# Sample-token attention: key halves interleaved across partitions, loads moved to the GpSimd DMA queue and products to VectorE

A Trainium2 kernel in Tile, reviewed for correctness before it was run.

## The reference

~~~python
import math
import jax, jax.numpy as jnp
from jax import lax
import numpy as np
D_MODEL = 1024
BATCH = 1
SEQ = 1024
DEPTH = 1
DEC_BATCH = 8
DEC_SEQ = 4
PAST_LEN = 2048
PAGE_SIZE = 128
D_CONV = 512
CONV_WIDTH = 31
HEAD_DIM = 64
HEADS_PER_GROUP = 4
GROUPS = ((128, 1), (512, 4), (2048, 16))
N_ATT_HEADS = HEADS_PER_GROUP * len(GROUPS)
D_ATT = N_ATT_HEADS * HEAD_DIM
D_ATT_OUT = HEADS_PER_GROUP * HEAD_DIM
D_FF = ((8 * D_MODEL + 3 * 256 - 1) // (3 * 256)) * 256
D_PLE = 256
BLK = 128
N_IN = 2 * D_CONV + 3 * D_ATT + 2 * D_MODEL
EPS = 1e-6
NEG_INF = -1e30
kernel_name = "hybrid_conformer_dilated_attn_decode_step"
def _rms_norm(x, g):
    xf = x.astype(jnp.float32)
    y = xf * lax.rsqrt(jnp.mean(xf * xf, axis=-1, keepdims=True) + EPS)
    return (y * g.astype(jnp.float32)).astype(x.dtype)
def _layer_norm(x, g, b):
    xf = x.astype(jnp.float32)
    mu = jnp.mean(xf, axis=-1, keepdims=True)
    xc = xf - mu
    y = xc * lax.rsqrt(jnp.mean(xc * xc, axis=-1, keepdims=True) + EPS)
    return (y * g.astype(jnp.float32) + b.astype(jnp.float32)).astype(x.dtype)
def _alibi_slopes():
    return 2.0 ** (-8.0 * (jnp.arange(N_ATT_HEADS, dtype=jnp.float32) + 1.0) / N_ATT_HEADS)
def _dilated_prompt(q, k, v, slopes, window, dil):
    B, S, H, Dh = q.shape
    span = dil * BLK
    S_pad = -(-S // span) * span
    nb = S_pad // span
    pad = ((0, 0), (0, S_pad - S), (0, 0), (0, 0))
    def split(a):
        return jnp.pad(a, pad).reshape(B, nb, BLK, dil, H, Dh)
    def with_prev(a):
        prev = jnp.pad(a, ((0, 0), (1, 0), (0, 0), (0, 0), (0, 0), (0, 0)))[:, :-1]
        return jnp.concatenate([prev, a], axis=2)
    qb = split(q)
    kk = with_prev(split(k))
    vv = with_prev(split(v))
    s = jnp.einsum('bnqrhd,bnkrhd->bnrhqk', qb, kk,
                   preferred_element_type=jnp.float32) * (1.0 / math.sqrt(Dh))
    qi = jnp.arange(BLK)[:, None]
    ki = jnp.arange(2 * BLK)[None, :]
    dist = qi + BLK - ki
    band = (dist >= 0) & (dist <= window // dil)
    first = (jnp.arange(nb)[:, None, None] > 0) | (ki >= BLK)
    mask = band[None] & first
    bias = -slopes[:, None, None] * (dist * dil).astype(jnp.float32)[None]
    s = jnp.where(mask[None, :, None, None], s + bias[None, None, None], NEG_INF)
    m = jnp.max(s, axis=-1, keepdims=True)
    p = jnp.exp(s - m)
    l = jnp.sum(p, axis=-1, keepdims=True)
    p = p / l
    o = jnp.einsum('bnrhqk,bnkrhd->bnqrhd', p, vv.astype(jnp.float32))
    o = o.reshape(B, S_pad, H, Dh)[:, :S]
    lse = (m + jnp.log(l))[..., 0]
    lse = jnp.transpose(lse, (0, 1, 4, 2, 3)).reshape(B, S_pad, H)[:, :S]
    return o, lse
def _dilated_sample(q, k_all, v_all, slopes, window, dil, L):
    T = q.shape[1]
    Dh = q.shape[-1]
    j = jnp.arange(window // dil + 1)
    idx = L + jnp.arange(T)[:, None] - j[None, :] * dil
    valid = idx >= 0
    idx_c = jnp.maximum(idx, 0)
    kg = k_all[:, idx_c]
    vg = v_all[:, idx_c]
    s = jnp.einsum('bthd,btjhd->bhtj', q, kg,
                   preferred_element_type=jnp.float32) * (1.0 / math.sqrt(Dh))
    bias = -slopes[:, None, None] * (j * dil).astype(jnp.float32)[None, None, :]
    s = jnp.where(valid[None, None], s + bias[None], NEG_INF)
    m = jnp.max(s, axis=-1, keepdims=True)
    p = jnp.exp(s - m)
    l = jnp.sum(p, axis=-1, keepdims=True)
    p = p / l
    o = jnp.einsum('bhtj,btjhd->bthd', p, vg.astype(jnp.float32))
    lse = jnp.transpose((m + jnp.log(l))[..., 0], (0, 2, 1))
    return o, lse
def _mixer(h, conv_buf, kv_bufs, w_in, w_dw, b_dw, ln_g, ln_b, w_conv_out, w_att_out, w_out):
    B, S, _ = h.shape
    z = h @ w_in
    o_q = 2 * D_CONV
    o_k = o_q + D_ATT
    o_v = o_k + D_ATT
    o_g = o_v + D_ATT
    u = z[..., :D_CONV] * jax.nn.sigmoid(z[..., D_CONV:o_q])
    q = z[..., o_q:o_k].reshape(B, S, N_ATT_HEADS, HEAD_DIM)
    k = z[..., o_k:o_v].reshape(B, S, N_ATT_HEADS, HEAD_DIM)
    v = z[..., o_v:o_g].reshape(B, S, N_ATT_HEADS, HEAD_DIM)
    gate_c = jax.nn.sigmoid(z[..., o_g:o_g + D_MODEL])
    gate_a = jax.nn.sigmoid(z[..., o_g + D_MODEL:])
    if conv_buf is None:
        conv_buf = jnp.zeros((B, CONV_WIDTH - 1, D_CONV), u.dtype)
    xin = jnp.concatenate([conv_buf.astype(u.dtype), u], axis=1)
    new_conv = xin[:, -(CONV_WIDTH - 1):]
    c = lax.conv_general_dilated(xin, w_dw[:, None, :], (1,), 'VALID',
                                 dimension_numbers=('NWC', 'WIO', 'NWC'),
                                 feature_group_count=D_CONV) + b_dw
    c = jax.nn.silu(_layer_norm(c, ln_g, ln_b))
    y_conv = c @ w_conv_out
    slopes = _alibi_slopes()
    outs, lses, new_kv = [], [], []
    for g, (window, dil) in enumerate(GROUPS):
        hs = slice(g * HEADS_PER_GROUP, (g + 1) * HEADS_PER_GROUP)
        qg, kg, vg = q[:, :, hs], k[:, :, hs], v[:, :, hs]
        kv_new = jnp.stack([kg, vg], axis=2)
        if kv_bufs is None:
            o, lse = _dilated_prompt(qg, kg, vg, slopes[hs], window, dil)
            new_kv.append(kv_new[:, -min(window, S):])
        else:
            buf = kv_bufs[g].astype(kv_new.dtype)
            L = buf.shape[1]
            kv_all = jnp.concatenate([buf, kv_new], axis=1)
            o, lse = _dilated_sample(qg, kv_all[:, :, 0], kv_all[:, :, 1], slopes[hs], window, dil, L)
            new_kv.append(kv_all[:, -L:])
        outs.append(o)
        lses.append(lse)
    wts = jax.nn.softmax(jnp.stack(lses, axis=0), axis=0)
    o = jnp.sum(wts[..., None] * jnp.stack(outs, axis=0), axis=0)
    y_att = o.reshape(B, S, D_ATT_OUT).astype(h.dtype) @ w_att_out
    mix = (gate_c * y_conv + gate_a * y_att) @ w_out
    return mix, new_conv, new_kv
def _layer(x, p, conv_buf, kv_bufs, g_mix, w_in, w_dw, b_dw, ln_g, ln_b, w_conv_out, w_att_out,
           w_out, g_ffn, w_ffn_gate, w_ffn_up, w_ffn_down, g_ple, w_ple_gate, w_ple):
    mix, new_conv, new_kv = _mixer(_rms_norm(x, g_mix), conv_buf, kv_bufs, w_in, w_dw, b_dw,
                                   ln_g, ln_b, w_conv_out, w_att_out, w_out)
    x = x + mix
    hf = _rms_norm(x, g_ffn)
    x = x + (jax.nn.silu(hf @ w_ffn_gate) * (hf @ w_ffn_up)) @ w_ffn_down
    x = x + jax.nn.sigmoid(_rms_norm(x, g_ple) @ w_ple_gate) * (p.astype(x.dtype) @ w_ple)
    return x, new_conv, new_kv
def setup_inputs(seed: int = 0) -> dict:
    key = jax.random.key(seed)
    ks = iter(jax.random.split(key, 40))
    f32 = jnp.float32
    def nrm(shape, scale):
        return jax.random.normal(next(ks), shape, f32) * scale
    def gain(shape):
        return 1.0 + 0.01 * jax.random.normal(next(ks), shape, f32)
    d = {}
    d["x_prompt"] = nrm((BATCH, SEQ, D_MODEL), 1.0)
    d["x_sample"] = nrm((DEC_BATCH, DEC_SEQ, D_MODEL), 1.0)
    d["state_conv"] = nrm((DEPTH, DEC_BATCH, CONV_WIDTH - 1, D_CONV), 0.5)
    for g, (window, _) in enumerate(GROUPS):
        d["cache_kv_g%d" % g] = nrm((DEPTH, DEC_BATCH, min(window, PAST_LEN), 2, HEADS_PER_GROUP, HEAD_DIM), 1.0)
    d["p_prompt"] = nrm((DEPTH, BATCH, SEQ, D_PLE), 1.0)
    d["p_sample"] = nrm((DEPTH, DEC_BATCH, DEC_SEQ, D_PLE), 1.0)
    d["g_mix"] = gain((DEPTH, D_MODEL))
    d["w_in"] = nrm((DEPTH, D_MODEL, N_IN), D_MODEL ** -0.5)
    d["w_dw"] = nrm((DEPTH, CONV_WIDTH, D_CONV), CONV_WIDTH ** -0.5)
    d["b_dw"] = nrm((DEPTH, D_CONV), 0.01)
    d["ln_g"] = gain((DEPTH, D_CONV))
    d["ln_b"] = nrm((DEPTH, D_CONV), 0.01)
    d["w_conv_out"] = nrm((DEPTH, D_CONV, D_MODEL), D_CONV ** -0.5)
    d["w_att_out"] = nrm((DEPTH, D_ATT_OUT, D_MODEL), D_ATT_OUT ** -0.5)
    d["w_out"] = nrm((DEPTH, D_MODEL, D_MODEL), D_MODEL ** -0.5)
    d["g_ffn"] = gain((DEPTH, D_MODEL))
    d["w_ffn_gate"] = nrm((DEPTH, D_MODEL, D_FF), D_MODEL ** -0.5)
    d["w_ffn_up"] = nrm((DEPTH, D_MODEL, D_FF), D_MODEL ** -0.5)
    d["w_ffn_down"] = nrm((DEPTH, D_FF, D_MODEL), D_FF ** -0.5)
    d["g_ple"] = gain((DEPTH, D_MODEL))
    d["w_ple_gate"] = nrm((DEPTH, D_MODEL, D_MODEL), D_MODEL ** -0.5)
    d["w_ple"] = nrm((DEPTH, D_PLE, D_MODEL), D_PLE ** -0.5)
    d["g_final"] = gain((D_MODEL,))
    return d
def reference(x_prompt, x_sample, state_conv, cache_kv_g0, cache_kv_g1, cache_kv_g2, p_prompt, p_sample,
              g_mix, w_in, w_dw, b_dw, ln_g, ln_b, w_conv_out, w_att_out, w_out, g_ffn, w_ffn_gate,
              w_ffn_up, w_ffn_down, g_ple, w_ple_gate, w_ple, g_final):
    xp, xs = x_prompt, x_sample
    conv_p, conv_s = [], []
    kv_p = [[], [], []]
    kv_s = [[], [], []]
    for i in range(DEPTH):
        lw = (g_mix[i], w_in[i], w_dw[i], b_dw[i], ln_g[i], ln_b[i], w_conv_out[i], w_att_out[i],
              w_out[i], g_ffn[i], w_ffn_gate[i], w_ffn_up[i], w_ffn_down[i], g_ple[i], w_ple_gate[i], w_ple[i])
        xp, ncp, nkvp = _layer(xp, p_prompt[i], None, None, *lw)
        xs, ncs, nkvs = _layer(xs, p_sample[i], state_conv[i],
                               (cache_kv_g0[i], cache_kv_g1[i], cache_kv_g2[i]), *lw)
        conv_p.append(ncp)
        conv_s.append(ncs)
        for g in range(len(GROUPS)):
            kv_p[g].append(nkvp[g])
            kv_s[g].append(nkvs[g])
    y_prompt = _rms_norm(xp, g_final)
    y_sample = _rms_norm(xs, g_final)
    return (y_prompt, y_sample, jnp.stack(conv_p), jnp.stack(conv_s),
            jnp.stack(kv_p[0]), jnp.stack(kv_s[0]), jnp.stack(kv_p[1]), jnp.stack(kv_s[1]),
            jnp.stack(kv_p[2]), jnp.stack(kv_s[2]))
_first_inputs = setup_inputs
def setup_inputs(seed=0):
    import zlib
    import numpy as np
    out = dict(_first_inputs(seed))
    spreads = {}
    factors = {}
    for name, (base, spread) in spreads.items():
        noise = np.random.default_rng([zlib.crc32(name.encode()), seed]).standard_normal(out[name].shape)
        drawn = base * np.exp(spread * noise) if base else spread * noise
        out[name] = __import__('jax').numpy.asarray(drawn.astype(out[name].dtype))
    for name, factor in factors.items():
        out[name] = (out[name] * factor).astype(out[name].dtype)
    return out
_narrow_inputs = setup_inputs
def setup_inputs(seed=0):
    out = dict(_narrow_inputs(seed))
    wider = {'g_mix': 6.36,
     'b_dw': 9.5,
     'ln_g': 12.0,
     'ln_b': 12.0,
     'g_ffn': 9.85,
     'g_ple': 12.0,
     'g_final': 6.41}
    for name, times in wider.items():
        mean = out[name].mean()
        out[name] = (mean + times * (out[name] - mean)).astype(out[name].dtype)
    return out
_drawn_inputs = setup_inputs
def setup_inputs(seed=0):
    import zlib
    import numpy as np
    out = dict(_drawn_inputs(seed))
    spreads = {}
    factors = {'g_ple': 2.901}
    for name, (base, spread) in spreads.items():
        noise = np.random.default_rng([zlib.crc32(name.encode()), seed]).standard_normal(out[name].shape)
        drawn = base * np.exp(spread * noise) if base else spread * noise
        out[name] = __import__('jax').numpy.asarray(drawn.astype(out[name].dtype))
    for name, factor in factors.items():
        out[name] = (out[name] * factor).astype(out[name].dtype)
    return out
~~~

## The kernel before

This version passed the check below.

Parts that the change does not touch are left out, as marked.

~~~python
import math
from collections import deque
from contextlib import ExitStack
import concourse.bass as bass
import concourse.tile as tile
from concourse import mybir
from concourse._compat import with_exitstack
F32 = mybir.dt.float32
F32R = mybir.dt.float32r
I32 = mybir.dt.int32
AF = mybir.ActivationFunctionType
OP = mybir.AluOpType
AX = mybir.AxisListType.X
PSUM = bass.MemoryType.PSUM
DRAM = bass.MemoryType.DRAM
D = 1024
DC = 512
TP = 1024
T = 1056
NCH = 3
C = 352
CP = (352, 352, 320)
KD = 8
FT = 22
F_CHUNKS = (6, 6, 5, 5)
EPS = 1e-6
NEG = -1e30
DIL = (1, 4, 16)
NB = (8, 8, 8)
SOFF = (0, 132, 261, 390)
V_MIX, V_FFN, V_PLE, V_FIN, V_BDW, V_LNG, V_LNB, V_WDW = 0, 8, 16, 24, 32, 36, 40, 44
V_N = V_WDW + 4 * 31
PRIO = 300
PACE = 5
Q = 264
NS = 2
KEPT = (2, 3, 4, 5, 6)
@with_exitstack
def hybrid_layer(ctx: ExitStack, tc: tile.TileContext, I, O):
    nc = tc.nc
    te, ve, ac, gp, sy = nc.tensor, nc.vector, nc.scalar, nc.gpsimd, nc.sync
    def pool(name, **kw):
        return tc.tile_pool(name=name, bufs=1, reuse_waits="tile", **kw)
    consts = ctx.enter_context(pool("consts"))
    dram = ctx.enter_context(tc.tile_pool(name="dram", bufs=1, space=DRAM))
# ... lines 46 to 48 left out
    psx = ctx.enter_context(tc.tile_pool(name="psx", bufs=2, space=PSUM, reuse_waits="tile"))
    ident = consts.tile([128, 128], F32, name="ident")
    ones = consts.tile([128, 128], F32, name="ones")
    vec = consts.tile([128, V_N], F32, name="vec")
# ... lines 53 to 60 left out
    for i in range(FT):
        order += [(I["w_fg"][i], 8, "pair"), (I["w_fu"][i], 8, "pair")]
    for fc, nf in enumerate(F_CHUNKS):
        order += [(I["w_fd"][fc, i, :, :nf], nf) for i in range(8)]
# ... lines 65 to 70 left out
    def stage():
        if order:
            src, n, *kind = order.popleft()
            st = wp.tile([128, 8, 128], F32, name="wst", tag="wst", bufs=2)
            sy.dma_start(st[:, :n, :], src)
            staged.append((st, n, *kind))
    def prepare():
        if staged and "pair" not in staged[0]:
            st, n, *kind = staged.popleft()
            p, b = (keep[0], len(KEPT)) if kind else (wp, 2)
            hi = p.tile([128, 8, 128], F32R, name="whi", tag="whi", bufs=b)
            lo = p.tile([128, 8, 128], F32R, name="wlo", tag="wlo", bufs=b)
            with tc.high_priority(offset=PRIO):
                last_act[0] = ac.activation(hi[:, :n, :], st[:, :n, :], AF.Copy)
                ve.tensor_tensor(lo[:, :n, :], st[:, :n, :], hi[:, :n, :].bitcast(F32), op=OP.subtract)
# ... lines 86 to 93 left out
    def mm3(ps, w, ks, rhs):
        hi, lo = w
        n = len(ks)
        for i, (k, (rh, rl)) in enumerate(zip(ks, rhs)):
            te.matmul(ps, hi[:, k, :], rh, start=(i == 0), stop=False)
            te.matmul(ps, hi[:, k, :], rl, start=False, stop=False)
            te.matmul(ps, lo[:, k, :], rh, start=False, stop=(i == n - 1))
    STEPS = ("M1", "M5", "M6", "M3", "M7", "M2", "M4")
    def pair_parts(px, n_pairs):
        tags = ((wp, "whi"), (wp, "wlo"), (px, "wx"))
        count = [0]
        def part(x, k):
            p, tag = tags[count[0] % 3]
            count[0] += 1
            t = p.tile([128, 2, k, 128], F32R, name="wq", tag=tag, bufs=2)
# ... lines 109 to 111 left out
        def total(a, b, op, k):
            t = px.tile([128, k, 128], F32, name="ws", tag="ws", bufs=3)
# ... lines 114 to 138 left out
    class Parts:
        def __init__(self, px, n_pairs, ahead=5):
            self.it, self.ahead, self.made = pair_parts(px, n_pairs), ahead, deque()
        def make(self):
            with tc.high_priority(offset=PRIO):
                f = next(self.it, None)
                if f:
# ... lines 146 to 153 left out
    def mm_part(ps, w, h, start, k):
        for i in range(k):
            te.matmul(ps, w[:, 0, i], h[:, 0, i], start=start and i == 0, stop=False, skip_group_check=True)
            te.matmul(ps, w[:, 0, i], h[:, 1, i], start=False, stop=False, skip_group_check=True)
            te.matmul(ps, w[:, 1, i], h[:, 0, i], start=False, stop=i == k - 1, skip_group_check=True)
    def split(hi, lo, x):
        ac.activation(hi, x, AF.Copy)
# ... lines 161 to 165 left out
    def pace(n=1):
        for _ in range(n):
            if copies and last_act[0] is not None:
                dst, src = copies.popleft()
                with tc.issue_after(last_act[0].ins):
                    ac.dma_start(dst, src)
    for nm, rows in (("kg1", 128), ("vg1", 128), ("kg2", 128), ("vg2", 128)):
        for q in range(4):
            copies.append((O["o_" + nm][32 * q:32 * q + 32], I[nm][32 * q:32 * q + 32, 1:, :]))
    for nm in ("kg0", "vg0"):
        copies.append((O["o_" + nm], I[nm][0:32, 4:, :]))
    for b in range(8):
        for q in range(4):
# ... lines 179 to 185 left out
    def misc():
        return psx.tile([128, 512], F32, name="misc", tag="misc")
    J3 = (0, 128, 224)
    def rstd_cols(p, sqs, n=float(D)):
        w = 3 * len(sqs)
        ps = misc()
        for i, sq in enumerate(sqs):
            sq = sq if isinstance(sq, list) else [sq]
            for j, o in enumerate(J3):
                for n_, s_ in enumerate(sq):
                    te.matmul(ps[:, 3 * i + j:3 * i + j + 1], s_[:, o:o + 128], ones[:, 0:1],
                              start=n_ == 0, stop=n_ == len(sq) - 1)
        t = p.tile([128, 3, 9], F32, name="nv", tag="nv", bufs=2)
# ... lines 199 to 208 left out
    def rstd_rows(cols, i=0):
        ps = misc()
        for j, o in enumerate(J3):
            te.transpose(ps[:, o:o + 128], cols[:, 3 * i + j:3 * i + j + 1].to_broadcast([128, 128]), ident)
        return ps[:, :C]
    def rstd(p, sq):
        return rstd_rows(rstd_cols(p, [sq]))
    def new_h():
        hi = hp.tile([128, KD, C], F32R, name="hhi", tag="hhi", bufs=3)
        lo = hp.tile([128, KD, C], F32R, name="hlo", tag="hlo", bufs=3)
# ... lines 219 to 223 left out
    ple_d = dram.tile([128, KD, T], F32, name="pled")
    gc_d = [dram.tile([128, T], F32, name=f"gcd{m}") for m in range(KD)]
    ga_d = [dram.tile([128, 2, T], F32, name=f"gad{m}") for m in range(KD)]
    x_d = [dram.tile([128, T], F32, name=f"xd{m}") for m in range(KD)]
    mid_d = [dram.tile([128, T], F32, name=f"midd{f}") for f in range(FT)]
    c_d = [dram.tile([128, 4, C], F32, name=f"cd{c}") for c in range(NCH)]
    scr = [[dram.tile([3, 32, 128], F32, name=f"scr{i}{g}") for g in range(3)] for i in range(2)]
    evs = ExitStack()
    ev = evs.enter_context(pool("ev"))
    def et_tile():
        return ev.tile([128, T], F32, name="et", tag="et", bufs=2)
    p1 = ExitStack()
    mm1 = p1.enter_context(tc.tile_pool(name="mm1", bufs=6, space=PSUM, reuse_waits="tile"))
    def mmtile(p):
        return p.tile([128, 512], F32, name="mm", tag="mm")
    p0 = ExitStack()
    xp = p0.enter_context(pool("x"))
    pin = xp.tile([128, NCH, 2, C], F32, name="pin")
    phl = xp.tile([128, 2, NCH, 2, C], F32R, name="phl")
# ... lines 243 to 245 left out
    for c in range(NCH):
        x = xp.tile([128, KD, C], F32, name="x", tag="x", bufs=3)
# ... lines 248 to 252 left out
    sy.dma_start(vec, I["vec"])
    sy.dma_start(ident, I["ident"])
    for c in range(1, NCH):
        sy.dma_start(pin[:, c], I["p"][c])
# ... lines 257 to 261 left out
    def squares(c):
        x = xt[c]
        sqs = []
        for q in range(4):
            sq = xp.tile([128, 2, C], F32, name="sq", tag="sq", bufs=8)
# ... lines 267 to 271 left out
        else:
            gp.tensor_tensor(sqs[0], sqs[0], sqs[1], op=OP.add)
            ve.tensor_tensor(sqs[2], sqs[2], sqs[3], op=OP.add)
            ve.tensor_tensor(sqs[0], sqs[0], sqs[2], op=OP.add)
# ... lines 276 to 278 left out
    def scale(c, r):
        x = xt[c]
        hT[c] = hi, lo = new_h()
        for k in range(KD):
            ve.scalar_tensor_tensor(x[:, k], x[:, k], vcol(V_MIX + k), r, op0=OP.mult, op1=OP.mult)
            ac.activation(hi[:, k], x[:, k], AF.Copy)
            (gp if k % 2 else ve).tensor_tensor(lo[:, k], x[:, k], hi[:, k].bitcast(F32), op=OP.subtract)
    def ple_tiles(m0, w):
        ets = [xp.tile([128, T], F32, name="pe", tag="pe", bufs=5) for _ in range(4)]
# ... lines 288 to 293 left out
        for m in range(4):
            sy.dma_start(ple_d[:, m0 + m], ets[m])
    with tc.high_priority(offset=PRIO):
        cols = [rstd_cols(xp, [squares(0)]), rstd_cols(xp, [squares(c) for c in (1, 2)])]
        scale(0, rstd_rows(cols[0]))
    for c in range(1, NCH):
        ac.activation(phl[:, 0, c], pin[:, c], AF.Copy)
        gp.tensor_tensor(phl[:, 1, c], pin[:, c], phl[:, 0, c].bitcast(F32), op=OP.subtract)
    ple_tiles(0, wple)
    with tc.high_priority(offset=PRIO):
        for c in (1, 2):
            scale(c, rstd_rows(cols[1], c - 1))
    ple_tiles(4, slab())
    p0.close()
    def proj(evac, psp):
        w = slab()
        for c in range(NCH):
            ps = mmtile(psp)
            mm3(ps[:, :C], w, range(KD), pairs(hT[c]))
            with tc.high_priority(offset=PRIO):
                evac(c, ps)
        if psp is mm1:
# ... lines 316 to 318 left out
    acc = up.tile([128, 4, T], F32, name="acc")
    U = up.tile([128, 4, 30 + TP], F32, name="U")
    Us = up.tile([128, 4, 8, 34], F32, name="Us")
    win = up.tile([128, 32, 31], F32, name="win")
    ve.memset(U[:, :, 0:30], 0.0)
    sy.dma_start(Us, I["state"])
    def conv_ops(ct):
        w0 = V_WDW + 31 * ct
        def first():
            ve.tensor_scalar(acc[:, ct, :TP], U[:, ct, :TP], vcol(w0), vcol(V_BDW + ct),
                             op0=OP.mult, op1=OP.add)
        bg.append(first)
        def tap(j):
            def f():
# ... lines 333 to 337 left out
        def samp():
            u = Us[:, ct]
            src = bass.AP(tensor=u.tensor, offset=u.offset, ap=[u.ap[0], [34, 8], [1, 4], [1, 31]])
            wv = vec[:, w0:w0 + 31]
            wb = wv[:, None, :].to_broadcast([128, 32, 31]).rearrange("p (b n) j -> p b n j", n=4)
            w4 = win.rearrange("p (b n) j -> p b n j", n=4)
            ve.tensor_tensor(w4, src, wb, op=OP.mult)
        def samp2():
            so = acc[:, ct, TP:].rearrange("p (n b) -> p b n", b=8)
# ... lines 347 to 351 left out
    def layer_norm():
        s2s = []
        for c in range(NCH):
            a = acc[:, :, c * C:(c + 1) * C]
            t = up.tile([128, 2, C], F32, name="lt", tag="lt", bufs=2)
            ve.tensor_tensor(t, a[:, :2], a[:, 2:], op=OP.add)
            ve.tensor_tensor(t[:, 0], t[:, 0], t[:, 1], op=OP.add)
            ps = misc()
            te.matmul(ps[:, :C], ones, t[:, 0], start=True, stop=True)
            s2 = up.tile([128, C], F32, name="ls", tag="ls", bufs=3)
            for k in range(4):
# ... lines 363 to 365 left out
                else:
                    q = up.tile([128, C], F32, name="lq", tag="lq", bufs=2)
# ... lines 368 to 382 left out
            n = CP[c]
            ve.tensor_tensor(U[:, ct, 30 + c * C:30 + c * C + n], ps[:, :n], sig[:, c * C:c * C + n],
                             op=OP.mult)
            if n < C:
                ve.tensor_tensor(Us[:, ct, :, 30:34].rearrange("p b n -> p n b"),
                                 ps[:, n:C].rearrange("p (n b) -> p n b", b=8),
                                 sig[:, TP:].rearrange("p (n b) -> p n b", b=8), op=OP.mult)
        proj(glu, mm1)
        conv_ops(ct)
    sy.dma_start(O["o_convp"], U[:, :, TP:TP + 30])
    sy.dma_start(O["o_convs"], Us)
    for dst in gc_d + [d[:, 0] for d in ga_d]:
        et = et_tile()
        proj(lambda c, ps: ac.activation(et[:, c * C:(c + 1) * C], ps[:, :C], AF.Sigmoid), mm1)
        sy.dma_start(dst, et)
    pump(1000)
    with tc.high_priority():
        layer_norm()
    cv.close()
    p1.close()
    os_ = ExitStack()
    op_ = os_.enter_context(pool("o", side="right"))
    ohi = op_.tile([128, 2, T], F32R, name="ohi")
    olo = op_.tile([128, 2, T], F32R, name="olo")
    sp = os_.enter_context(pool("samp", side="right"))
    p2 = ExitStack()
    ap_ = p2.enter_context(pool("att"))
    psm = p2.enter_context(tc.tile_pool(name="mm2", bufs=2, space=PSUM, reuse_waits="tile"))
    pss = p2.enter_context(tc.tile_pool(name="ps_s", bufs=2, space=PSUM, reuse_waits="tile"))
    psn = p2.enter_context(tc.tile_pool(name="ps_n", bufs=1, space=PSUM, reuse_waits="tile"))
    ap_.tile([128, 3, 8, 2], F32, name="mcol", tag="mcol", bufs=2)
    for nm, sh, b in ([(f"vt{g}", [128, 8, 2, 65], 1) for g in range(3)] +
                      [("pt", [128, 512], 2), ("bcot", [128, 2, 512], 2), ("negm", [128, 3, 8, 2], 1),
                       ("rl", [128, 8], 2), ("S2", [128, 2, 1024], 1), ("S1", [128, 2, 1536], 1),
                       ("mrow", [2, TP], 1), ("bias", [128, 2, 256], 1)] +
                      [(nm, [128, T], 1) for nm in "qkv"] + [("S0", [128, 2, 1920], 1)]):
        ap_.tile(sh, F32, name=nm, tag=nm, bufs=b)
    CK, HK = 8, 64
    oacc = sp.tile([128, 3, 64], F32, name="oacc")
    sv = sp.tile([128, 8, 3], F32, name="sv")
    vacc = sp.tile([128, CK, 64], F32, name="vacc")
    both = sp.tile([128, 64], F32, name="both")
    ve.tensor_tensor(both, ident[:, :64], ident[:, 64:], op=OP.add)
    def rows(t, width, first, pair, n):
        return bass.AP(tensor=t.tensor, offset=t.offset + 2 * pair * width + first,
                       ap=[[4 * width, 32], [width, 2], [1, n]])
    def sample_ops(pair, g):
        n_new = 4 if g == 0 else 1
        nk = HK + n_new
        st = {}
        def load():
            st["s"] = sp.tile([128, HK + 4], F32, name="sc", tag="sc", bufs=2)
            st["b"] = b = sp.tile([128, HK + 4], F32, name="sbias", tag="sbias", bufs=2)
            gp.memset(b[0:64, HK:], NEG)
            for hf in range(2):
                n = nk if hf else HK
                sy.dma_start(b[64 * hf:64 * hf + 64, :n], rows(I["sbias"], SOFF[3], SOFF[g] + HK * hf, pair, n))
            st["q"] = a = sp.tile([128, 64], F32, name="sq", tag="sq", bufs=2)
            for hf in range(2):
                sy.dma_start(a[64 * hf:64 * hf + 64], scr[pair][g][0].rearrange("t (e d) -> (t e) d", d=64))
        def k_part(kt, off, n):
            gp.tensor_tensor(kt, kt, st["q"][:, None, :].to_broadcast([128, n, 64]), op=OP.mult)
            ve.tensor_reduce(st["s"][:, off:off + n], kt, axis=AX, op=OP.add)
        def smax():
            s = st["s"][:, :nk]
            ve.tensor_tensor(s, s, st["b"][:, :nk], op=OP.add)
            ve.tensor_reduce(sv[:, 0, g:g + 1], s, axis=AX, op=OP.max)
            ve.tensor_scalar(sv[:, 1, g:g + 1], sv[:, 0, g:g + 1], -1.0, None, op0=OP.mult)
            ac.activation(s, s, AF.Exp, bias=sv[:, 1, g:g + 1], accum_out=sv[:, 2, g:g + 1])
        def v_part(vt, off, n):
            p = st["s"][:, off:off + n, None].to_broadcast([128, n, 64])
            if off == 0:
                gp.tensor_tensor(vacc, vt, p, op=OP.mult)
            else:
                gp.tensor_tensor(vt, vt, p, op=OP.mult)
                ve.tensor_tensor(vacc[:, :n], vacc[:, :n], vt, op=OP.add)
        def kt_tile():
            return sp.tile([128, CK, 64], F32, name="kt", tag="kt", bufs=4)
        def steps(nm, part):
            for i in range(0, HK, CK):
                def f(i=i):
                    kt = kt_tile()
                    for hf in range(2):
                        sy.dma_start(kt[64 * hf:64 * hf + 64].rearrange("p n d -> p (n d)"),
                                     rows(I[f"{nm}g{g}"], 128 * 64, (HK * hf + i) * 64, pair, CK * 64))
                    part(kt, i, CK)
                bg.append(f)
            def new():
                kt = kt_tile()
                src = scr[pair][g]["qkv".index(nm)]
                gp.memset(kt[0:64, :n_new], 0.0)
                if g == 0:
                    for j in range(4):
                        sy.dma_start(kt[64 + 16 * j:80 + 16 * j, :4],
                                     src.rearrange("(n b) (e d) -> (b e) n d", n=4, d=64))
                else:
                    sy.dma_start(kt[64:, 0], src.rearrange("t (e d) -> (t e) d", d=64))
                part(kt[:, :n_new], HK, n_new)
            bg.append(new)
        bg.append(load)
        steps("k", k_part)
        bg.append(smax)
        steps("v", v_part)
        bg.append(lambda: ve.tensor_reduce(oacc[:, g], vacc.rearrange("p n d -> p d n"), axis=AX, op=OP.add))
    def sample_out(pair):
        ve.tensor_reduce(sv[:, 3, 0:1], sv[:, 0], axis=AX, op=OP.max)
        ps = misc()
        te.transpose(ps[0:1, :128], sv[:, 3, 0:1], ident)
        room = sp.tile([128, CK, 64], F32, name="kt", tag="kt", bufs=4)
        row, ow = room[0:1, 0:2], room[:, 2:4].rearrange("p a b -> p (a b)")[:, :65]
        o, so = room[0:64, 4], room[:, 5, :32]
        ve.tensor_copy(row.rearrange("o h t -> o (h t)"), ps[0:1, :128])
        ve.tensor_tensor(row[:, 0], row[:, 0], row[:, 1], op=OP.max)
        ve.tensor_copy(row[:, 1], row[:, 0])
        te.transpose(ps[:, 128:129], row.rearrange("o h t -> o (h t)"), ident[0:1, 0:1])
        ve.tensor_scalar(sv[:, 3, 1:2], ps[:, 128:129], -1.0, None, op0=OP.mult)
        ac.activation(sv[:, 4], sv[:, 0], AF.Exp, bias=sv[:, 3, 1:2])
        ve.tensor_tensor(sv[:, 5], sv[:, 4], sv[:, 2], op=OP.mult)
        ve.tensor_reduce(ow[:, 64:65], sv[:, 5], axis=AX, op=OP.add)
        ve.tensor_scalar(ow[:, :64], oacc[:, 0], sv[:, 4, 0:1], None, op0=OP.mult)
        for g in (1, 2):
            ve.scalar_tensor_tensor(ow[:, :64], oacc[:, g], sv[:, 4, g:g + 1], ow[:, :64],
                                    op0=OP.mult, op1=OP.add)
        ps = misc()
        te.matmul(ps[:64, :65], both, ow, start=True, stop=True)
        ve.reciprocal(sv[:64, 6, 0:1], ps[:64, 64:65])
        ve.tensor_scalar(o, ps[:64, :64], sv[:64, 6, 0:1], None, op0=OP.mult)
        ps = misc()
        te.transpose(ps[:64, :64], o, ident[:64, :64])
        for e in range(2):
            ve.tensor_copy(so[64 * e:64 * e + 64], ps[:64, :64].rearrange("d (t e) -> d e t", e=2)[:, e])
        split(ohi[:, pair, TP:], olo[:, pair, TP:], so)
    def group_view(t, g):
        return t[:, :TP].rearrange("p (r u) -> p u r", r=DIL[g])
    def evac_group(t, g, c, ps, i):
        d, n = DIL[g], CP[c]
        def cp(out, src):
            if i == 3:
                ve.tensor_copy(out, src)
            else:
                ac.activation(out, src, AF.Copy, scale=0.125 if i == 0 else 1.0)
        if d == 1:
            cp(t[:, c * C:(c + 1) * C], ps[:, :C])
            return
        u0, un = c * C // d, n // d
        cp(group_view(t, g)[:, u0:u0 + un, :], ps[:, :n].rearrange("p (u r) -> p u r", r=d))
        if n < C:
            cp(t[:, TP:], ps[:, n:C])
    def blocks(g):
        if g == 0:
            return [(128 * b, 128 * max(b - 1, 0), 256 if b else 128, 0 if b else 128) for b in range(8)]
        if g == 1:
            return [(256 * r + 128 * ub, 256 * r, 128 + 128 * ub, 128 - 128 * ub)
                    for r in range(4) for ub in range(2)]
        return [(128 * j, 128 * j, 128, 0) for j in range(8)]
    BL = [blocks(g) for g in range(3)]
    SW = [sum(b[2] for b in BL[g]) for g in range(3)]
    def softmax_ops(pair, S, VT, mcol):
        st = {}
        def rows(g, hf):
            def f():
                if "row" not in st:
                    st["row"] = ap_.tile([2, TP], F32, name="mrow", tag="mrow", bufs=1)
                mrow = st["row"]
                ps = misc()
                for b in range(4):
                    te.transpose(ps[0:2, 128 * b:128 * b + 128], mcol[:, g, 4 * hf + b, :], ident)
                if g == 0:
                    ve.tensor_copy(mrow[:, 512 * hf:512 * hf + 512], ps[0:2, :])
                    return
                d = DIL[g]
                nat = mrow.rearrange("e (u r) -> e u r", r=d)[:, :, d // 2 * hf:d // 2 * (hf + 1)]
                ve.tensor_tensor(nat, nat, ps[0:2, :].rearrange("e (r u) -> e u r", r=d // 2), op=OP.max)
            return f
        def back():
            mrow = st["row"]
            mrow2 = ap_.tile([128, 2, 512], F32, name="mrow2", tag="bcot", bufs=2)[0:2].rearrange(
                "e a b -> e (a b)")
# ... lines 561 to 563 left out
            for g in range(3):
                for b in range(8):
                    if g == 0:
                        src = mrow[:, 128 * b:128 * b + 128]
                    elif g == 1:
                        r, ub = b // 2, b % 2
                        src = mrow.rearrange("e (u r) -> e r u", r=4)[:, r, 128 * ub:128 * ub + 128]
                    else:
                        src = mrow2[:, 128 * b:128 * b + 128]
                    i = 2 * (8 * g + b)
                    te.transpose(ps[:, i:i + 2], src, ident[0:2, 0:2])
            st["neg"] = ap_.tile([128, 3, 8, 2], F32, name="negm", tag="negm", bufs=1)
            ve.tensor_scalar(st["neg"].rearrange("p g b e -> p (g b e)"), ps[:, :48], -1.0, None,
                             op0=OP.mult)
        ops = [rows(g, hf) for g in range(3) for hf in range(2)] + [back]
        for e in range(2):
            hd = {}
            def begin(hd=hd):
                hd["N"] = [psn.tile([128, 512], F32, name=f"N{i}", tag=f"N{i}") for i in range(2)]
                hd["started"] = [False, False]
            def pv(hd, bank, out, vk, p):
                te.matmul(out, vk, p, start=not hd["started"][bank], stop=False, skip_group_check=True)
                hd["started"][bank] = True
            todo = []
# ... lines 588 to 593 left out
            def part_op(i0, e=e, hd=hd, todo=todo):
                def f():
# ... lines 596 to 599 left out
                    ps = pss.tile([128, 512], F32, name="ps_s", tag="ps_s")
# ... lines 601 to 604 left out
                    for i, (g, b, kb, so, head, off, nk) in enumerate(part):
                        te.transpose(ps[:, 128 * i:128 * i + 128], S[g][:, e, so:so + 128], ident)
                    pt = ap_.tile([128, 512], F32, name="pt", tag="pt", bufs=2)
                    n = 128 * len(part)
                    if pair or (i0 // 4) % 2:
                        ac.activation(pt[:, :n], ps[:, :n], AF.Copy)
                    else:
                        ve.tensor_copy(pt[:, :n], ps[:, :n])
                    for i, (g, b, kb, so, head, off, nk) in enumerate(part):
# ... lines 614 to 620 left out
                        else:
                            for hf in range(2):
                                pv(hd, hf,
                                   Nb[hf][:65].rearrange("p (u r) -> p r u", r=16)[:, 2 * b:2 * b + 2, :],
                                   vk, p.rearrange("k (r u) -> k r u", r=2)[:, :, 32 * hf:32 * hf + 32])
                return f
            ops += [part_op(i0) for i0 in range(0, len(todo), 4)]
            def recip(e=e, hd=hd):
                t = ap_.tile([128, 2, 512], F32, name="lrow", tag="bcot", bufs=2)
                ps = misc()
                for hf in range(2):
                    ac.activation(t[64:65, hf], hd["N"][hf][64:65, :], AF.Copy)
                for b in range(8):
                    te.transpose(ps[:, b:b + 1], t[64:65, b // 4, 128 * (b % 4):128 * (b % 4) + 128],
                                 ident[64:65, 64:65])
                hd["rl"] = ap_.tile([128, 8], F32, name="rl", tag="rl", bufs=2)
                ve.reciprocal(hd["rl"], ps[:, :8])
            def fin(hf, e=e, hd=hd):
                def f():
                    t = ap_.tile([128, 2, 512], F32, name="bcot", tag="bcot", bufs=2)
                    ps = misc()
                    for b in range(4):
                        te.transpose(ps[:64, 128 * b:128 * b + 128],
                                     hd["rl"][:, 4 * hf + b:4 * hf + b + 1].to_broadcast([128, 64]), ident)
                    ac.activation(t[:64, 0], ps[:64, :], AF.Copy)
                    h = slice(64 * e, 64 * e + 64)
                    ve.tensor_tensor(t[h, 1], hd["N"][hf][:64, :], t[:64, 0], op=OP.mult)
                    s = slice(512 * hf, 512 * hf + 512)
                    split(ohi[h, pair, s], olo[h, pair, s], t[h, 1])
                return f
            ops += [recip, fin(0), fin(1)]
        bga.extend(ops)
    for pair in range(2):
        S, VT = [], []
        mcol = ap_.tile([128, 3, 8, 2], F32, name="mcol", tag="mcol", bufs=2)
        for g in range(3):
            bt = ap_.tile([128, 2, 256 if g < 2 else 128], F32, name="bias", tag="bias", bufs=1)
            sy.dma_start(bt, I[f"bias{g}"][pair])
            qkv = []
            for i, nm in enumerate("qkv"):
                t = ap_.tile([128, T], F32, name=nm, tag=nm, bufs=1)
# ... lines 662 to 664 left out
                if i == 1:
                    q, k = qkv
                    s = ap_.tile([128, 2, SW[g]], F32, name=f"S{g}", tag=f"S{g}", bufs=1)
                    S.append(s)
                    off = 0
                    for b0 in range(0, 8, 2):
                        pss2 = [pss.tile([128, 2, 256], F32, name="ps_s", tag="ps_s") for e in range(2)]
                        for b in (b0, b0 + 1):
                            q0, k0, nk, _ = BL[g][b]
                            for e in range(2):
                                h = slice(64 * e, 64 * e + 64)
                                te.matmul(pss2[e][:, b - b0, :nk], q[h, q0:q0 + 128], k[h, k0:k0 + nk],
                                          start=True, stop=True)
                        for b in (b0, b0 + 1):
                            q0, k0, nk, o = BL[g][b]
                            for e in range(2):
                                ve.tensor_tensor_reduce(out=s[:, e, off:off + nk], in0=pss2[e][:, b - b0, :nk],
                                                        in1=bt[:, e, o:o + nk], scale=1.0, scalar=-3e38,
                                                        op0=OP.add, op1=OP.max,
                                                        accum_out=mcol[:, g, b, e:e + 1])
                            off += nk
            v = qkv[2]
            for i, t in ((0, k), (1, v)):
                if g == 0:
                    sy.dma_start(O["o_p0"][i, pair], t[:, 896:1024])
                elif g == 1:
                    sy.dma_start(O["o_p1"][i, pair],
                                 t[:, :TP].rearrange("p (r u) -> p r u", r=4)[:, :, 128:])
                else:
                    sy.dma_start(O["o_p2"][i, pair], t[:, :TP])
            vt = ap_.tile([128, 8, 2, 65], F32, name=f"vt{g}", tag=f"vt{g}", bufs=1)
            VT.append(vt)
            ve.memset(vt[:, :, :, 64:65], 1.0)
            for b0 in range(0, 8, 4):
                ps = misc()
                for b in range(4):
                    te.transpose(ps[:, 128 * b:128 * b + 128],
                                 v[:, 128 * (b0 + b):128 * (b0 + b) + 128], ident)
                for e in range(2):
                    ac.activation(vt[:, b0:b0 + 4, e, :64],
                                  ps.rearrange("p (b e d) -> p b e d", b=4, e=2)[:, :, e, :], AF.Copy)
            ps = misc()
            for i in range(3):
                te.transpose(ps[0:32, 128 * i:128 * i + 128], qkv[i][:, TP:], ident)
            st = ap_.tile([32, 3, 128], F32, name="stok", tag="bcot", bufs=2)
            ac.activation(st, ps[0:32, :384].rearrange("p (i f) -> p i f", i=3), AF.Copy)
            sy.dma_start(scr[pair][g].rearrange("i t f -> t i f"), st)
            sy.dma_start(O["o_new"][g, :, :, 128 * pair:128 * pair + 128].rearrange("i t f -> t i f"),
                         st[:, 1:, :])
            sample_ops(pair, g)
        bg.append(lambda pair=pair: sample_out(pair))
        softmax_ops(pair, S, VT, mcol)
        while bga:
            pump(4, bga)
# ... lines 719 to 743 left out
    mm = ctx.enter_context(tc.tile_pool(name="mm3", bufs=6, space=PSUM, reuse_waits="tile"))
    ga_dma = [None]
    def ga_load(c, m):
        s = slice(c * C, (c + 1) * C)
        t = lp.tile([128, 2, C], F32, name="ga", tag="ga", bufs=12)
# ... lines 749 to 753 left out
    def accum_sq(p, c, m, end=False, at=None, into=None):
        x = x1[:, m if at is None else at, cs_(c)]
        if m == 0:
            sqa[c] = p.tile([128, C], F32, name="sqa", tag="sqa", bufs=3) if into is None else into
            ac.activation(sqa[c], x, AF.Square)
        else:
            t = p.tile([128, C], F32, name="sqt", tag="sqt", bufs=2)
# ... lines 761 to 775 left out
    mixes = [(lm.tile([128, KD, C], F32R, name="mh"), lm.tile([128, KD, C], F32R, name="ml")),
# ... lines 777 to 780 left out
    for m in range(KD):
        if m % 4 == 0:
            w = slab()
        for c in range(NCH):
# ... lines 785 to 789 left out
            ve.tensor_tensor(ga[:, 0], ps[:, :C], ga[:, 0], op=OP.mult)
            gp.tensor_tensor(ga[:, 0], ga[:, 0], ga[:, 1], op=OP.add)
            split(mixes[c][0][:, m], mixes[c][1][:, m], ga[:, 0])
    os_.close()
    late.close()
    xp1 = ctx.enter_context(pool("x1", side="right"))
    x1 = xp1.tile([128, KD, T], F32, name="x1")
    rT = xp1.tile([128, T], F32, name="r")
# ... lines 798 to 800 left out
    KH = KD // 2
    B = {}
# ... lines 803 to 807 left out
    def room(steps):
        for j in steps:
            for s in range(NS):
                B[j, s] = fh.tile([128, 2, KH, Q], F32R, name="hq", tag="hq", bufs=NS * len(steps))
    room(("M1", "M5"))
    def sets(m, t):
        return x1[:, m].rearrange("p (s t q) -> p s t q", s=NS, t=2)[:, :, t]
# ... lines 815 to 846 left out
    fh = f1.enter_context(pool("fh"))
    room(STEPS[:1:-1])
    parts = Parts(px, FT)
    for s in range(NS):
# ... lines 851 to 860 left out
    for f in range(FT):
        X, V, Z, G, U = ({} for _ in range(5))
        for j in STEPS:
            w = parts.next()
            for s in range(NS):
# ... lines 866 to 874 left out
                if j == "M1":
                    G[s] = fe.tile([128, 2, Q], F32, name="fg", tag="fg", bufs=3)
                    ac.activation(G[s][:, 0], bank, AF.Copy)
                elif j == "M5":
                    U[s] = fe.tile([128, Q], F32, name="fu", tag="fu", bufs=3)
# ... lines 880 to 909 left out
    msts = [msp.tile([128, T], F32, name=f"mst{i}") for i in range(3)]
    fp = fs.enter_context(pool("ffn", side="right"))
    rooms = [fp.tile([128, 2, T], F32R, name=f"mid{i}") for i in range(max(F_CHUNKS) + 1)]
    nfc = len(F_CHUNKS)
    mids = deque()
    def mid_load(f):
        st, mid = msts[f % len(msts)], rooms[-1 - f % len(rooms)]
        sy.dma_start(st, mid_d[f])
        with tc.high_priority(offset=2 * PRIO):
            split(mid[:, 0], mid[:, 1], st)
        mids.append((mid[:, 0], mid[:, 1]))
# ... lines 921 to 941 left out
    def y_out(c, r):
        for k in range(0, KD, 2):
            y = lp2.tile([128, 2, C], F32, name="y", tag="y", bufs=4)
            (ve if c == 2 else gp).tensor_tensor(y, x1[:, k:k + 2, cs_(c)], r[:, None, :].to_broadcast([128, 2, C]),
                                                 op=OP.mult)
            (sy if k % 4 else ac).dma_start(O["o_y"][c, :, k:k + 2], y)
    pls = [None] * NCH
    wpg = [None] * KD
    for cs, ms in (((0, 1), range(KD)), ((2,), (7, 2, 3, 4, 5, 6, 0, 1))):
        for i, m in enumerate(ms):
# ... lines 952 to 954 left out
            for c in cs:
                s = slice(c * C, (c + 1) * C)
                pl = lp2.tile([128, C], F32, name="pl", tag="pl", bufs=6)
# ... lines 958 to 960 left out
                sg = lp2.tile([128, C], F32, name="sg", tag="sg", bufs=3)
# ... lines 962 to 974 left out
def _layout(inp):
# ... lines 976 to 978 left out
    out = {}
    def tok(xp, xs, kt):
        x = np.concatenate([xp[0], xs.transpose(1, 0, 2).reshape(32, -1)], axis=0)
        return np.ascontiguousarray(x.T.reshape(kt, 128, NCH, C).transpose(2, 1, 0, 3))
    out["x"] = tok(a["x_prompt"], a["x_sample"], 8)
    out["p"] = tok(a["p_prompt"][0], a["p_sample"][0], 2)
    def tiles(w):
        K, M = w.shape
# ... lines 987 to 997 left out
    order += list(range(26, 42))
    for pair in range(2):
        for g in range(3):
            order += [8 + 6 * i + 2 * g + pair for i in range(3)]
    out["w_in"] = np.ascontiguousarray(wi[order])
    out["w_ple"] = slabs(a["w_ple"][0])
# ... lines 1004 to 1008 left out
    wd = a["w_ffn_down"][0]
    fd = np.zeros((len(F_CHUNKS), 8, 128, max(F_CHUNKS), 128), f)
    f0 = 0
    for i, nf in enumerate(F_CHUNKS):
# ... lines 1013 to 1025 left out
    g0 = a["cache_kv_g0"][0]
    for i, nm in enumerate("kv"):
        b = g0[:, :, i].transpose(0, 2, 1, 3).reshape(32, 128, 64)
        out[nm + "g0"] = np.ascontiguousarray(np.concatenate([b] * 4, axis=0))
        for g in (1, 2):
            c = a[f"cache_kv_g{g}"][0]
            c = c.reshape(8, 128, DIL[g], 2, 4, 64)[:, :, :4, i]
            out[f"{nm}g{g}"] = np.ascontiguousarray(c.transpose(2, 0, 3, 1, 4).reshape(128, 128, 64))
    out["rest2"] = np.ascontiguousarray(
        a["cache_kv_g2"][0].reshape(8, 128, 16, 512)[:, :, 4:])
# ... lines 1036 to 1059 left out
_OUTS = {
# ... lines 1061 to 1098 left out
def _program(shapes):
    import concourse.bacc as bacc
    nc = bacc.Bacc("TRN2", target_bir_lowering=False, num_devices=1)
    I = {k: nc.dram_tensor("in_" + k, s, F32, kind="ExternalInput").ap() for k, s in shapes.items()}
    O = {k: nc.dram_tensor(k, s, F32, kind="ExternalOutput").ap() for k, s in _OUTS.items()}
# ... lines 1104 to 1113 left out
~~~

## The change

The sample attention splits each (token, head) row's 128 cached positions into two halves. This version puts the two halves of row r in neighbouring partitions 2r and 2r+1 instead of r and r+64, so one 128-partition DMA fetches a whole `kt` block and one fetches the repeated query. The loads are issued from GpSimd, and the products with q and p run on VectorE. The bias rows, the new-token rows, the pair-summing matrix `both` and the max over the two halves in `sample_out` follow the new order.

~~~diff
--- before.py
+++ after.py
@@ -421,28 +421,28 @@
     oacc = sp.tile([128, 3, 64], F32, name="oacc")
     sv = sp.tile([128, 8, 3], F32, name="sv")
     vacc = sp.tile([128, CK, 64], F32, name="vacc")
     both = sp.tile([128, 64], F32, name="both")
-    ve.tensor_tensor(both, ident[:, :64], ident[:, 64:], op=OP.add)
-    def rows(t, width, first, pair, n):
-        return bass.AP(tensor=t.tensor, offset=t.offset + 2 * pair * width + first,
-                       ap=[[4 * width, 32], [width, 2], [1, n]])
+    ve.tensor_tensor(both, ident[:, 0::2], ident[:, 1::2], op=OP.add)
+    def dims(t, offset, ap):
+        return bass.AP(tensor=t.tensor, offset=t.offset + offset, ap=ap)
     def sample_ops(pair, g):
         n_new = 4 if g == 0 else 1
         nk = HK + n_new
         st = {}
         def load():
             st["s"] = sp.tile([128, HK + 4], F32, name="sc", tag="sc", bufs=2)
             st["b"] = b = sp.tile([128, HK + 4], F32, name="sbias", tag="sbias", bufs=2)
-            gp.memset(b[0:64, HK:], NEG)
+            gp.memset(b, NEG)
             for hf in range(2):
                 n = nk if hf else HK
-                sy.dma_start(b[64 * hf:64 * hf + 64, :n], rows(I["sbias"], SOFF[3], SOFF[g] + HK * hf, pair, n))
+                gp.dma_start(b[hf::2, :n], dims(I["sbias"], 2 * pair * SOFF[3] + SOFF[g] + HK * hf,
+                                                [[4 * SOFF[3], 32], [SOFF[3], 2], [1, n]]))
             st["q"] = a = sp.tile([128, 64], F32, name="sq", tag="sq", bufs=2)
-            for hf in range(2):
-                sy.dma_start(a[64 * hf:64 * hf + 64], scr[pair][g][0].rearrange("t (e d) -> (t e) d", d=64))
+            q = scr[pair][g][0]
+            gp.dma_start(a, dims(q, 0, [[64, 64], [0, 2], [1, 64]]))
         def k_part(kt, off, n):
-            gp.tensor_tensor(kt, kt, st["q"][:, None, :].to_broadcast([128, n, 64]), op=OP.mult)
+            ve.tensor_tensor(kt, kt, st["q"][:, None, :].to_broadcast([128, n, 64]), op=OP.mult)
             ve.tensor_reduce(st["s"][:, off:off + n], kt, axis=AX, op=OP.add)
         def smax():
             s = st["s"][:, :nk]
             ve.tensor_tensor(s, s, st["b"][:, :nk], op=OP.add)
@@ -451,33 +451,33 @@
             ac.activation(s, s, AF.Exp, bias=sv[:, 1, g:g + 1], accum_out=sv[:, 2, g:g + 1])
         def v_part(vt, off, n):
             p = st["s"][:, off:off + n, None].to_broadcast([128, n, 64])
             if off == 0:
-                gp.tensor_tensor(vacc, vt, p, op=OP.mult)
+                ve.tensor_tensor(vacc, vt, p, op=OP.mult)
             else:
-                gp.tensor_tensor(vt, vt, p, op=OP.mult)
+                ve.tensor_tensor(vt, vt, p, op=OP.mult)
                 ve.tensor_tensor(vacc[:, :n], vacc[:, :n], vt, op=OP.add)
         def kt_tile():
             return sp.tile([128, CK, 64], F32, name="kt", tag="kt", bufs=4)
         def steps(nm, part):
             for i in range(0, HK, CK):
                 def f(i=i):
                     kt = kt_tile()
-                    for hf in range(2):
-                        sy.dma_start(kt[64 * hf:64 * hf + 64].rearrange("p n d -> p (n d)"),
-                                     rows(I[f"{nm}g{g}"], 128 * 64, (HK * hf + i) * 64, pair, CK * 64))
+                    gp.dma_start(kt.rearrange("p n d -> p (n d)"),
+                                 dims(I[f"{nm}g{g}"], (2 * pair * 128 + i) * 64,
+                                      [[4 * 128 * 64, 32], [HK * 64, 4], [1, CK * 64]]))
                     part(kt, i, CK)
                 bg.append(f)
             def new():
                 kt = kt_tile()
                 src = scr[pair][g]["qkv".index(nm)]
-                gp.memset(kt[0:64, :n_new], 0.0)
+                gp.memset(kt[:, :n_new], 0.0)
                 if g == 0:
                     for j in range(4):
-                        sy.dma_start(kt[64 + 16 * j:80 + 16 * j, :4],
+                        gp.dma_start(kt[32 * j + 1:32 * j + 32:2, :4],
                                      src.rearrange("(n b) (e d) -> (b e) n d", n=4, d=64))
                 else:
-                    sy.dma_start(kt[64:, 0], src.rearrange("t (e d) -> (t e) d", d=64))
+                    gp.dma_start(kt[1::2, 0], src.rearrange("t (e d) -> (t e) d", d=64))
                 part(kt[:, :n_new], HK, n_new)
             bg.append(new)
         bg.append(load)
         steps("k", k_part)
@@ -488,14 +488,14 @@
         ve.tensor_reduce(sv[:, 3, 0:1], sv[:, 0], axis=AX, op=OP.max)
         ps = misc()
         te.transpose(ps[0:1, :128], sv[:, 3, 0:1], ident)
         room = sp.tile([128, CK, 64], F32, name="kt", tag="kt", bufs=4)
-        row, ow = room[0:1, 0:2], room[:, 2:4].rearrange("p a b -> p (a b)")[:, :65]
+        row, ow = room[0:1, 0:2].rearrange("o a b -> o (a b)").rearrange("o (t h) -> o t h", h=2), room[:, 2:4].rearrange("p a b -> p (a b)")[:, :65]
         o, so = room[0:64, 4], room[:, 5, :32]
-        ve.tensor_copy(row.rearrange("o h t -> o (h t)"), ps[0:1, :128])
-        ve.tensor_tensor(row[:, 0], row[:, 0], row[:, 1], op=OP.max)
-        ve.tensor_copy(row[:, 1], row[:, 0])
-        te.transpose(ps[:, 128:129], row.rearrange("o h t -> o (h t)"), ident[0:1, 0:1])
+        ve.tensor_copy(row, ps[0:1, :128].rearrange("o (t h) -> o t h", h=2))
+        ve.tensor_tensor(row[:, :, 0], row[:, :, 0], row[:, :, 1], op=OP.max)
+        ve.tensor_copy(row[:, :, 1], row[:, :, 0])
+        te.transpose(ps[:, 128:129], row.rearrange("o t h -> o (t h)"), ident[0:1, 0:1])
         ve.tensor_scalar(sv[:, 3, 1:2], ps[:, 128:129], -1.0, None, op0=OP.mult)
         ac.activation(sv[:, 4], sv[:, 0], AF.Exp, bias=sv[:, 3, 1:2])
         ve.tensor_tensor(sv[:, 5], sv[:, 4], sv[:, 2], op=OP.mult)
         ve.tensor_reduce(ow[:, 64:65], sv[:, 5], axis=AX, op=OP.add)
~~~

## The check

The check is the build for the chip, then a run in the instruction-level simulator with its race detector on. The run must end, and the outputs must be finite and agree with the reference within bounds. The ways it can end:

A. it passes
B. a data race: two accesses to the same memory (SBUF, PSUM or DRAM) that nothing orders, a PSUM bank conflict among them
C. a semaphore race: a wait that different increments can meet, or an increment or clear that is not ordered with a wait and can change what the wait sees
D. deadlock or hang: instructions wait on each other for ever, whether the build finds the cycle, the simulator stops, or the run times out
E. NaN or inf turns up in an output or on the way
F. wrong values: finite, but they differ from the reference by more than the check allows
G. a read of memory that was never written or still holds another tile's data, or an access out of bounds
H. the build refuses the kernel: no space, an operand or instruction that the hardware rules do not allow, or a check of the builder such as low-precision accumulation
I. the chip stops the program with an error

## The review, before the run

The main risk is a layout mismatch, because every producer and consumer of the half index must agree on p = 2r + hf, with r = 2t + e.

**Cache blocks.**
- The source is `[[4 * 128 * 64, 32], [HK * 64, 4], [1, CK * 64]]` at offset `(2 * pair * 128 + i) * 64`.
- The middle step is 4096, so k = 0..3 reads 0, 4096, 8192, 12288. That is e·8192 + hf·4096, and a head row is 128·64 = 8192.
- Partition 4t + 2e + hf therefore gets positions 64·hf + i onward. The last block, i = 56, ends at position 63 of its half, so nothing runs out of bounds.

**Bias.**
- `b[hf::2, :n]` takes 64 rows from the same source offsets as the old `rows`.
- Even rows get 64 columns and odd rows get nk (68 or 65). `gp.memset(b, NEG)` fills the whole tile first, so even rows keep NEG in columns 64 to nk and nothing is read unwritten.
- The memset and both DMAs overlap in the same tile, so Tile orders them as write after write.

**Query.**
- `[[64, 64], [0, 2], [1, 64]]` yields row r twice, in partitions 2r and 2r+1. A source may repeat elements.
- The AP is built by hand from a DRAM tile that `sy.dma_start(scr[pair][g]...)` writes. It keeps `t.tensor` and the offset, as the existing `samp` does with `Us`, so the dependency on that write should still be seen.

**New tokens.**
- For g = 0, old partition 64 + 16j + m becomes 2(16j + m) + 1. `kt[32 * j + 1:32 * j + 32:2, :4]` has exactly those 16 partitions.
- For g > 0, `kt[1::2, 0]` has 64 rows matching `(t e)`.
- Even rows are zeroed by `gp.memset(kt[:, :n_new], 0.0)`. Their score is 0 + NEG, so their weight is 0.

**Merge.**
- `both` = `ident[:, 0::2] + ident[:, 1::2]` is 1 where p // 2 = r, so the matmul sums a pair into row r. The output order `(t e)` is unchanged.
- `row` is [1, 64, 2] with steps 2 and 1. The max is taken over h and copied back, and `o t h -> o (t h)` merges into 128 contiguous elements.
- The in-place max reads and writes the same addresses, and the copy goes to disjoint ones.

**Engines and ordering.**
- `kt` is written by a GpSimd DMA, multiplied and reduced on VectorE, then released. Every compute read of `kt` or `b` covers all 128 partitions, so it overlaps each strided DMA write even if the tracker handles the partition step coarsely.
- `vacc` is now written and reduced only on VectorE.

**Slots.**
- `kt` keeps 4 slots, and `sc`, `sbias` and `sq` keep 2 each. First-write order within each tag is unchanged.
- A held `kt` only needs `sc` slots whose users come earlier in code order, so no slot cycle appears.

**Hardware rules.**
- Compute operands step one partition and start at partition 0. Stepped partitions appear only as dim 0 of DMA destinations. The Trainium skill's SBUF page confines the dim-0 one-row rule to compute engines.
- VectorE inputs share a start quadrant.
- GpSimd touches no PSUM.
- The largest transfer has 128 runs of 2 KiB, so descriptor counts are small. No transfer transposes or touches PSUM, so GpSimd DMA is legal.
- The earlier code already paired a [64, n] destination with a [32, 2, n] source, so differing shapes of this kind with equal element counts are accepted.

**Numerics.** The products stay fp32. Each half still gets its own max, corrected by `sv[:, 4]` against the shared pair max.

**Removed name.** The visible code has no other use of the outer `rows`; `softmax_ops` defines its own.

**Least trusted place.** The partition-stepped DMA destinations `b[hf::2, :n]` and `kt[1::2, 0]` are new here, and so is GpSimd as a DMA issuer in the visible code. A builder restriction, or a race detector that treats interleaved rows as overlapping, would show up there. `b[0::2]` and `b[1::2]` share no byte, and the Trainium skill's DMA page takes the partition from dim 0, where this step lies.

Chances: A 80%, B 5%, C 1%, D 2%, E 1%, F 4%, G 2%, H 4%, I 1%.

Forecast: A

## The result

The version passed the check. It also gave the right result on a Trainium2 chip.

## Which parts matter

Each of these was run through the same check:

- the change without its part at lines 473 to 479 (from `gp.memset(kt[0:64, :n_new], 0.0)`) of the kernel before: gave wrong values ("output 0 (1, 1024, 1024): relative error 6.852e-07 (under 2e-2 is asked for); farthest at (0, 490, 440): 1.9531211853027344 for 1.9531135559082031 / output 1 (8, 4, 1024): relative error 1.123e-01 (under 2e-2 is asked for); farthest at (1, 2, 342): 0.30665323138237 for -0.5161105990409851 / output 2 (1, 1, 30, 512): relative error 5.393e-07 (under 2e-2 is asked for); farthest at (0, 0, 12, 491): 1.5105308294296265 for 1.5105335712432861")

## Why

The move holds because every line that names a half agrees on partition p = 2r + hf, with r = 2t + e.

**New-token rows, the part a run decides.** For g = 0, token t = 8j + b and head e give r = 16j + 2b + e, so the odd partition is 32j + 2(2b + e) + 1. `kt[32 * j + 1:32 * j + 32:2, :4]` names those 16 partitions in the `(b e)` order of the source. For the other groups, `kt[1::2, 0]` takes 64 rows in `(t e)` order.

With the old lines 473 to 479 kept, partitions 0 to 63 are zeroed and rows land in 64 to 127.
- Rows r below 32 then read zeros in their odd partition: the score is the bias alone and the value is zero, so the new token is lost.
- Rows r from 32 up read partition 2r + 1, which for groups 1 and 2 holds old row 2r - 63. That is the right row only at r = 63.
- Every byte is still written, so the result is finite but wrong. The run gave output 1 a relative error of 1.123e-01, farthest at (1, 2, 342). That is batch 1, step 2, so t = 17 and r is 34 or 35, inside the second class.
- The prompt outputs printed, 0 and 2, stayed near 6e-07.

**Even partitions of the tail.** They have no new token, yet the reduce and exp read them. `gp.memset(kt[:, :n_new], 0.0)` gives them zeros and `gp.memset(b, NEG)` gives them a bias of -1e30, so their weight is 0. Clearing only `0:64` beside the new DMAs would leave even partitions 64 to 126 unwritten in those columns (not run). The memsets cover all partitions, and the odd rows are filled after them. Tile orders the overlapping writes.

**Cache blocks.** The middle step `[HK * 64, 4]` is 4096, and a head row is 128·64 = 8192. Its four values are therefore (e, hf) = (0,0), (0,1), (1,0), (1,1), which is partition 4t + 2e + hf. A step of 8192 with count 4 would run into the other pair's heads (not run).

**Query and bias.** `[[64, 64], [0, 2], [1, 64]]` repeats row r in partitions 2r and 2r + 1. `b[hf::2, :n]` places the bias rows of each half in the same order.

**Merge.** `both` has ones at p = 2c and p = 2c + 1 in column c, so the matmul adds the two halves of a row. `row` is viewed as `o t h` with h = 2 and the max is over h, so both halves are shifted by one maximum. Leaving either in the old form would combine unrelated rows (not run).

**Ordering.** The hand-built APs keep `t.tensor`, so the read of `scr` is tied to the earlier `sy.dma_start(scr[pair][g]...)`. The check ran with its race detector on and found nothing. The `kt`, `sc`, `sbias` and `sq` tags keep their slot counts.

**Not settled.** Only one part was left out. The cache blocks, the bias, the query, `both`, the max, the change of DMA queue and the move of products to VectorE were not tested singly. Whether the version is faster is not shown.

## On a chip

A simulator pass leaves open whether the chip places the partition-stepped DMA destinations as the simulator does; the stated Trainium2 run gave the right result, so that is closed for the inputs used. The partition step of `kt[1::2, 0]` lies in dim 0, as the review noted. Timing, including GpSimd descriptor generation beside the added VectorE work, is not shown.

## The review in hindsight

The forecast of A was right. The deciding step was to fix "p = 2r + hf, with r = 2t + e" first and then work each producer and consumer against it. For the new tokens it carried "old partition 64 + 16j + m becomes 2(16j + m) + 1" through to the exact slice, which is the part the left-out run shows to be needed. It also closed the even rows with "Their score is 0 + NEG, so their weight is 0".

One step was thinner than the rest: "A held `kt` only needs `sc` slots whose users come earlier in code order" rests on no count of the tiles held at once. The slot counts did not change, and the check found no deadlock.

The least trusted place was named for builder and race-detector risk. The only failing run near it failed through layout, which the review had already worked out.

## What to carry to other kernels

When rows are re-ordered over partitions, write the new index formula once and check every load, mask, fill, pair sum and final merge against it. One piece left in the old order gave finite wrong values here, with no error raised, and the printed outputs that do not use it stayed below 1e-06 in relative error. Where the used rows become interleaved, check that the unused ones are still filled: a compute engine's operand must step one partition at a time, as the Trainium skill's page "SBUF — State Buffer" says, so clear the whole range first and let the DMA overwrite its rows, with the DMA ordered after the clear (Tile orders the overlapping writes here; without it a semaphore wait or, where the same engine issues both, an explicit drain is needed).
